# A change to a kernel

A Trainium2 kernel in raw Bass. Each change is traced through the code before it is run; then its result is given, and at the end why.

## The inputs

From the reference program:

~~~python
D_MODEL = 1024
BATCH = 1
SEQ = 512
DEPTH = 2
P_DIM = 256
D_FF = 2816
ML_HEADS = 4
ML_QK_DIM = 64
ML_V_DIM = 128
ML_CHUNK = 64
SW_Q_HEADS = 8
SW_KV_HEADS = 2
SW_HEAD_DIM = 64
WINDOW = 128
REL_BUCKETS = 32
REL_MAX_DIST = 128
EPS = 1e-6
ML_QK_W = ML_HEADS * ML_QK_DIM
ML_V_W = ML_HEADS * ML_V_DIM
SW_Q_W = SW_Q_HEADS * SW_HEAD_DIM
SW_KV_W = SW_KV_HEADS * SW_HEAD_DIM
SPLITS = (ML_QK_W, ML_QK_W, ML_V_W, ML_V_W, ML_HEADS, ML_HEADS, SW_Q_W, SW_KV_W, SW_KV_W, D_MODEL, D_MODEL)
D_IN = 2 * ML_QK_W + 2 * ML_V_W + 2 * ML_HEADS + SW_Q_W + 2 * SW_KV_W + 2 * D_MODEL
CHUNK = 128
D_MIX = D_MODEL
GMLP_HEADS = 4
GMLP_HEAD_DIM = 64
GMLP_W = GMLP_HEADS * GMLP_HEAD_DIM
SSD_HEADS = 6
SSD_HEAD_DIM = 64
SSD_W = SSD_HEADS * SSD_HEAD_DIM
SSD_GROUPS = 2
SSD_STATE = 64
SSD_CONV = 4
SSD_XBC = SSD_W + 2 * SSD_GROUPS * SSD_STATE
MLA_HEADS = 6
MLA_NOPE = 64
MLA_ROPE = 32
MLA_V = 64
MLA_W = MLA_HEADS * MLA_V
MLA_Q_RANK = 384
MLA_KV_RANK = 256
ROPE_BASE = 10000.0
def setup_inputs(seed=0):
    out = dict(first_inputs(seed))
    for name, value in second_inputs(seed + 1).items():
        if name != "x":
            out[name + "_2"] = value
    return out
def setup_inputs(seed=0):
    import zlib
    import numpy as np
    out = dict(_drawn_inputs(seed))
    spreads = {}
    factors = {'b_igate': 64.0,
     'q_norm': 6.9,
     'k_norm': 5.016,
     'sinks': 8.0,
     'ple_norm': 3.348,
     'norm_mix_g_2': 3.145,
     'gmlp_v_norm_g_2': 8.0,
     'gmlp_b_s_2': 8.0,
     'ssd_conv_b_2': 3.773,
     'ssd_norm_g_2': 18.49,
     'mla_q_norm_g_2': 8.0,
     'mla_kv_norm_g_2': 8.0,
     'norm_mlp_g_2': 2.956,
     'final_norm_g_2': 7.833,
     'ssd_d_2': 8.0}
    for name, (base, spread) in spreads.items():
        noise = np.random.default_rng([zlib.crc32(name.encode()), seed]).standard_normal(out[name].shape)
        drawn = base * np.exp(spread * noise) if base else spread * noise
        out[name] = __import__('jax').numpy.asarray(drawn.astype(out[name].dtype))
    for name, factor in factors.items():
        out[name] = (out[name] * factor).astype(out[name].dtype)
    return out
~~~

## The kernel

This version passes the check below. Parts that the changes do not touch are left out, as marked.

~~~python
from contextlib import ExitStack
import concourse.bass as bass
from concourse import mybir
F32 = mybir.dt.float32
F32R = mybir.dt.float32r
BF16 = mybir.dt.bfloat16
ALU = mybir.AluOpType
ACT = mybir.ActivationFunctionType
AX = mybir.AxisListType
P = 128
S = 512
D = 1024
KT = D // P
# ... lines 14 to 18 left out
ML_H = 4
# ... lines 20 to 46 left out
S2_IN, S2_QB, S2_KVB, S2_OUT, S2_MLP = 0, 18, 21, 24, 32
T2_IN, T2_QB, T2_KVB, T2_OUT, T2_MLP = 0, 18, 24, 31, 39
ORDER2 = [0, 1, 2, 3, 7, 8, 9, 10, 11, 12, 13, 14, 15, 16, 17, 4, 5, 6]
U_DT, U_C, U_Z = 9, 10, 15
R_FFN1, R_MIX, R_FFN2, R_PLE, R_MLOUT, R_QN, R_KN, R1 = 0, 8, 16, 24, 32, 36, 37, 38
Q_MIX, Q_MLP, Q_CQ, Q_CKV, Q_SSD, Q_GV, Q_CB, Q_CW, R2 = 0, 8, 16, 19, 21, 24, 26, 31, 51
# ... lines 53 to 59 stand in the diff
class Block1:
    base_slab, slabs, base_tile, tiles = 0, B1_SLABS, 0, B1_TILES
    norms, base_norm = 4, 0
class Block2:
    base_slab, slabs = 2 * B1_SLABS, B2_SLABS
    base_tile, tiles = 2 * B1_TILES, B2_TILES
# ... lines 66 to 68 left out
def at(layer, per_layer, const, i=None, step=0):
    e = const if layer is None else layer * per_layer + const
    return e if i is None else e + i * step
def program(nc, a):
    ctx = ExitStack()
    with ctx:
        cursor = [16512]
        def place(name, shape, dt=F32, offset=None):
            size = 2 if dt == BF16 else 4
            for n in shape[1:]:
                size *= n
            if offset is None:
                offset = cursor[0]
                cursor[0] += (size + 31) // 32 * 32
            return nc.alloc_sbuf_tensor_at(name, shape, dt, offset=offset)
        def sem(name):
            return ctx.enter_context(nc.semaphore(name))
        p2 = place("p2", [P, 2 * R2 + KT])
        small = place("small", [P, 64])
        g_first = small[:, 48:48 + KT]
        d_skip_now = place("d_skip_now", [P, 3])
        dt_now = place("dt_now", [SSD_H, 2])
        b_gate_now = place("b_gate_now", [ML_H, 2])
        pick = place("pick", [P, SSD_H], F32R)
        sinks_now = place("sinks_now", [P, SW_H])
        p1 = place("p1", [P, 2 * R1])
        assert cursor[0] <= 9 * 2048, cursor[0]
        cursor[0] = 9 * 2048
        x_sb = place("x_sb", [P, KT, S])
        xh = place("xh", [P, KT, S], F32R)
        xl = place("xl", [P, KT, S], F32R)
        raw = [place(f"raw{n}", [P, SLAB]) for n in range(RAW_SLOTS)]
        wh = [place(f"wh{n}", [P, SLAB], F32R) for n in range(SPLIT_SLOTS)]
        wl = [place(f"wl{n}", [P, SLAB], F32R) for n in range(SPLIT_SLOTS)]
        tmp_all = place("tmp_all", [P, 4, S])
        tmp = [tmp_all[:, n, :] for n in range(4)]
        p_tok = tmp_all[:, 0:2, :].rearrange("p a (b c) -> p (a b) c", b=2)
        rstd = place("rstd", [P, S])
        rows_hl = place("rows_hl", [P, S], F32R, offset=cursor[0])
        acc = place("acc", [P, S])
        var = place("var", [P, S])
# ... lines 110 to 124 stand in the diff
        pth = place("pth", [P, 2, S], F32R, offset=bias_at)
        ptl = place("ptl", [P, 2, S], F32R, offset=bias_at + 4096)
        rope = place("rope", [P, S], offset=bias_at)
        region = cursor[0]
        assert region % 2048 == 0
        def at_kb(name, kb, shape, dt=F32):
            return place(name, shape, dt, offset=region + int(kb * 1024))
# ... lines 132 to 134 left out
        rows1 = at_kb("rows1", 16, [R1, 2, P])
# ... lines 136 to 140 left out
        toep = place("toep", [P, TOEP], offset=bias_at)
        proj = at_kb("proj", 0, [P, 18, S])
        hah = at_kb("hah", 0, [P, ML_H, S], F32R)
        hal = at_kb("hal", 8, [P, ML_H, S], F32R)
# ... lines 145 to 148 left out
        num_sb = at_kb("num_sb", 50, [P, ML_H, S])
# ... lines 150 to 154 left out
        ml_rows = [at_kb(f"ml_row{n}", 68 + 2 * n, [ML_H, S]) for n in range(4)]
        ml_rows += [at_kb(f"ml_row{4 + n}", 58 + 2 * n, [ML_H, S]) for n in range(5)]
# ... lines 157 to 183 left out
        sd_p = [at_kb("sd_p0", 82, [P, 1280]), place("sd_p1", [P, 1280], offset=bias_at + 2048)]
# ... lines 185 to 193 left out
        assert region + 88 * 1024 <= nc.sbuf_usable_end, (region + 88 * 1024, nc.sbuf_usable_end)
        ident = const[:, C_IDENT:C_IDENT + P]
        mask_qs = const[:, C_MQS:C_MQS + P]
        mask_sq = const[:, C_MSQ:C_MSQ + P]
        tri_st = const[:, C_TRI:C_TRI + P]
        bank = [ctx.enter_context(nc.psum_tensor(f"bank{n}", [P, S], F32)) for n in range(4)]
        mb = ctx.enter_context(nc.psum_tensor("mb", [P, 4, S], F32))
        B4, B5, B6, B7 = (mb[:, n, :] for n in range(4))
        scratch = nc.dram_tensor("toeplitz_rows", [SW_H, P, TOEP], F32, kind="Internal").ap()
# ... lines 203 to 209 stand in the diff
            lg_ready lg_read mx_ready ex_ready share_ready pn_ready pt_ready pt_copied o_ready o_done
            sig_done mixed_ready p_landed p_turned pt_split sg_done half_read ple_added kr_landed
            gv_squared gv_ss gv_inv gv_rs gv_normed gv_turned gv_copied ws_landed ws_turned ws_copied
            gm_psum gm_done conv_done conv_silu z_silu xs_turned xs_copied
            dt_pre dt_log dt_rows_done dcol_turned dcol_copied cb_ready cb_copied abc_ready abc_copied sw_ready
# ... lines 215 to 217 left out
            fin_squared fin_y fin_turned fin_copied fin_scaled stored""".split()
# ... lines 219 to 223 left out
        def tiles_out(B, L, t, i=None, step=0):
            return at(L, B.tiles, B.base_tile + t + 1 + TILE_BANKS, i, step)
        def tiles_in(B, L, t, i=None, step=0):
# ... lines 227 to 233 left out
        def _(sp):
# ... lines 235 to 250 left out
            def ffn(L, wi, wo, n, with_p=False):
# ... lines 252 to 256 left out
                for half in range(2):
# ... lines 258 to 261 left out
                    if with_p and half == 0:
                        need = sp.lower_val(at(L, 2 * FT, 2 * FT))
                        sp.dma_start(p_tok, a["p"][bass.ds(L, 1), 0].rearrange("l (t p) c -> p (l t) c", p=P))\
                          .wait_op(s.hidden_ready, need, "sem-ge").then_inc(s.p_landed, 16)
                    for q in range(8, FT // 2):
                        load(Block1, L, n0 + q, as3(2, S), rows2c(wo, L, q * 2 * P, half * S))
            with sp.Fori(0, 2) as L:
# ... lines 269 to 273 left out
                with nc.allow_non_contiguous_dma("eight columns and parameters of a few bytes"):
                    need = sp.lower_val(L + 1)
                    sp.dma_start(gate_raw[:], cols(a["w_in"], L, GATE_COL, 8)).wait_op(s.gate_split, need, "sem-ge")\
                      .then_inc(s.gate_landed, 16)
# ... lines 278 to 280 left out
                sp.dma_start(sinks_now[:], a["sinks"][bass.ds(L, 1), :].to_broadcast([P, SW_H])).then_inc(s.small_landed, 16)
# ... lines 282 to 300 left out
            with sp.Fori(0, 2) as L:
# ... lines 302 to 305 left out
                for u, tile in enumerate(ORDER2):
                    if u == 4:
# ... lines 308 to 312 left out
                        with nc.allow_non_contiguous_dma("parameters of a few bytes"):
# ... lines 314 to 316 left out
                            for half in range(2):
                                skip = a["ssd_d_2"][bass.ds(L, 1), :].rearrange("l (i two) -> l two i", two=2)[:, half, :]
                                sp.dma_start(d_skip_now[half * 64:half * 64 + 64], skip.to_broadcast([64, 3]))\
# ... lines 320 to 367 left out
        def _(gp):
# ... lines 369 to 374 left out
            gp.sem_inc(s.gate_split, 1)
            gp.wait_ge(s.setup_rel, 2 * 16)
            gp.drain()
            gp.tensor_copy(rel_wide[:], rel[:, :, None].to_broadcast([33, SW_H, TOEP_REP])).then_inc(s.consts_ready, 1)
# ... lines 379 to 388 left out
        def _(pe):
# ... lines 390 to 395 left out
            def three(out, ah, al, bh, bl, first, last, new=False):
                one = pe.matmul(out, ah, bh, start=first, stop=False)
                if new:
                    one.then_inc(s.slab_used, 1)
                pe.matmul(out, ah, bl, start=False, stop=False)
                return pe.matmul(out, al, bh, start=False, stop=last)
# ... lines 402 to 424 left out
            def sum_squares(B, L, k):
                pe.wait_ge(s.ss_ready, half_no(B, L, k, 1))
                pe.matmul(B4, ones[:], acc[:], start=True, stop=True).then_inc(s.ss_psum, 1)
            def first_units(B, L, n, t, k, sum_early=False):
                ready = xl_wait(B, L, k)
                for half in range(2):
                    if half and not sum_early:
                        sum_squares(B, L, k)
                    for u in range(4):
# ... lines 434 to 438 left out
                        for kt in range(4 * half, 4 * half + 4):
# ... lines 440 to 442 left out
                            last = three(out, h[:, c:c + P], l[:, c:c + P], xh[:, kt, :], xl[:, kt, :], kt == 0,
# ... lines 444 to 448 left out
            def picked(h):
                return pick[64:96 + SSD_H, h:h + 1].to_broadcast([32 + SSD_H, P])
            def turn(out, in_, k=P):
                if k == P:
                    return pe.transpose(out, in_, ident)
                return pe.matmul(out, in_, const[0:k, C_IDENT:C_IDENT + k], start=True, stop=True)
            x_banks = [b[:] for b in bank] + [B4, B5, B6, B7]
# ... lines 456 to 466 left out
            for l in range(2):
                turn(B4[:, l * R1:(l + 1) * R1], rows1[:, l, :], R1)
                turn(B4[:, 2 * R1 + l * R2:2 * R1 + (l + 1) * R2], rows2[:, l, :], R2)
            turn(B4[:, 2 * R1 + 2 * R2:2 * R1 + 2 * R2 + KT], rows3[:], KT).then_inc(s.setup_t, 1)
            pe.wait_ge(s.consts_ready, 2)
            pe.wait_ge(s.setup_copied, X_ORDER.index(5) + 1)
            pe.matmul(B5[:, 0:TOEP], rel_wide[:].rearrange("k h r -> k (h r)"), onehot[:], start=True, stop=True)\
              .then_inc(s.rel_psum, 1)
            pe.wait_ge(s.setup_copied, 6)
            def ffn(L, k, n, t, wh_count):
                first_units(Block1, L, n, t, k)
                with pe.Fori(1, FT // 2) as i:
                    for u in range(4):
                        unit(Block1, L, n + u, t + u, xh, xl, i, 4)
                for half in range(2):
                    n0, t0 = n + 2 * FT + half * (FT // 2), t + 2 * FT + 4 * half
                    def down(q, i=None):
                        take_slab(Block1, L, n0 + q, i, 4)
                        h, l = wh[(n0 + q) % SPLIT_SLOTS], wl[(n0 + q) % SPLIT_SLOTS]
                        if half == 0:
                            pe.wait_ge(s.hidden_ready, at(L, 2 * FT, wh_count + 2 * q + 2, i, 8))
                        for kk_ in range(2):
                            kt = 2 * q + kk_ if i is None else i * 8 + (2 * q + kk_)
                            first, end = i is None and q == 0 and kk_ == 0, q == FT // 2 - 1 and kk_ == 1
                            for d in range(4):
# ... lines 492 to 495 left out
                                last = three(out, h[:, c:c + P], l[:, c:c + P], hh[:, kt, :], hl[:, kt, :], first, end,
# ... lines 497 to 506 left out
                            pe.wait_ge(s.p_landed, at(L, 16, 16))
                            for c in range(2):
                                for m in range(NT):
                                    last = turn(mb[:, c, m * P:(m + 1) * P], p_tok[:, m, c * P:(c + 1) * P])
                            last.then_inc(s.p_turned, 1)
            def mlstm(L):
# ... lines 513 to 523 stand in the diff
                    last.then_inc(s.v_turned, 1)
# ... lines 525 to 530 stand in the diff
                for u in range(13, 15):
                    more_in(L, u)
                pe.wait_ge(s.ml_rows_done, at(L, 1, 1))
                for t in range(NT):
                    last = turn(B5[:, ML_H * t:ML_H * t + ML_H], ml_rows[5][:, t * P:(t + 1) * P], ML_H)
                last.then_inc(s.c_turned, 1)
                more_in(L, 15)
                pe.wait_ge(s.emt_done, at(L, 1, 1))
                pe.wait_ge(s.rows_split, at(L, 1, 1))
                def minus_m(pair):
# ... lines 541 to 549 left out
                    else:
                        pe.matmul(B4, sel4[:], var[0:ML_H, :], start=True, stop=True).then_inc(s.bc_ready, 1)
                def scores(pair, j):
                    if j == 0:
                        pe.wait_ge(s.w_ready, at(L, 16, 8 * pair + 8))
                    elif j == 1 and pair:
                        pe.wait_ge(s.num_sq, at(L, ML_H, 2 * pair))
# ... lines 557 to 573 left out
                for pair in range(2):
# ... lines 575 to 583 left out
                    if pair:
                        for j in range(NT):
                            for h in range(ML_H):
                                o = ML_OFF[j]
                                last = pe.matmul(B5[32 * h:32 * h + 32, j * P:S], ones[:, 0:32], ml_p[h][:, o:o + S - j * P],
# ... lines 589 to 592 left out
                pe.wait_ge(s.num_sq, at(L, ML_H, ML_H))
                for h in range(ML_H):
                    last = pe.matmul(B7[32 * h:32 * h + 32, :], ones[:, 0:32], tmp[h][:], start=True, stop=True)
                last.then_inc(s.ml_ss, 1)
            def more_in(L, u):
                unit(Block1, L, S_IN + u, T_IN + u, xh, xl)
            def gate_unit(L, g, half=None):
                n, t = S_GATE + g, T_GATE + g
                if half is None:
                    unit(Block1, L, n, t, xh, xl)
# ... lines 603 to 607 left out
                for kt in range(4 * half, 4 * half + 4):
                    c = kt * P
                    last = three(bank[(Block1.base_tile + t) % TILE_BANKS][:], h[:, c:c + P], l[:, c:c + P], xh[:, kt, :],
                                 xl[:, kt, :], kt == 0, kt == KT - 1, new=kt == 0)
# ... lines 612 to 616 left out
            def swa(L):
                pe.wait_ge(s.qk_squared, at(L, 1, 1))
                for u, sel in ((0, C_SEL0), (4, C_SELK), (1, C_SEL), (2, C_SEL), (3, C_SEL)):
                    r = 32 * (u % 4)
                    last = pe.matmul(B6[r:r + 32, :], const[:, sel:sel + 32], qk_sq[:, u, :], start=u < 4, stop=u > 0)
# ... lines 622 to 625 left out
                for h in range(ML_H):
                    rows = slice(32 * h, 32 * h + 32)
                    pe.matmul(mb[:, h, :], const[rows, C_IDENT + 32 * h:C_IDENT + 32 * h + 1].to_broadcast([32, P]), acc[rows, :],
                              start=True, stop=True).then_inc(s.ml_bc, 1)
                gate_unit(L, 8)
                def root_broadcast(n):
                    u, r = QK_ORDER[n], 32 * (QK_ORDER[n] % 4)
                    back = C_BACKK if u == 4 else C_BACK
                    pe.matmul(mb[:, QK_BANK[n], :], const[r:r + 32, back:back + P], var[r:r + 32, :], start=True, stop=True)\
                      .then_inc(s.qk_bc, 1)
                pe.wait_ge(s.qk_rs, at(L, 1, 1))
                pe.wait_ge(s.ml_bc_read, at(L, ML_H, ML_H))
# ... lines 638 to 806 left out
            def ssd(L):
# ... lines 808 to 836 left out
                pe.wait_ge(s.rows_split, at(L, 1, 3))
# ... lines 838 to 876 left out
            def mla(L):
# ... lines 878 to 968 left out
                for part in range(2):
                    if part:
                        pe.wait_ge(s.ao_done, at(L, 3, 3))
                    for u in range(4):
# ... lines 973 to 978 left out
                        for kt in range(5, KT) if part else range(5):
                            c = kt * P
                            last = three(out, w[:, c:c + P], wlow[:, c:c + P], xh[:, kt, :], xl[:, kt, :], kt == 0,
# ... lines 982 to 986 left out
            for L in range(2):
# ... lines 988 to 992 left out
                for j in range(4, KT):
                    unit(B, L, S2_OUT + j, T2_OUT + j, xh, xl)
                for half in range(2):
# ... lines 996 to 998 left out
                    with pe.Fori(1 - half, HALF2 // 4) as i:
                        for u in range(4):
                            unit(B, L, n0 + u, t0 + u, xh, xl, i, 4)
                    for dh in range(2):
                        n1, t1 = n0 + HALF2 + 8 * dh, t0 + HALF2 + 4 * dh
                        def down(q, i=None):
                            take_slab(B, L, n1 + q, i, 4)
                            h, l = wh[(n1 + q) % SPLIT_SLOTS], wl[(n1 + q) % SPLIT_SLOTS]
                            if dh == 0:
                                pe.wait_ge(s.hidden_ready,
                                           at(L, FT2, 4 * FT + half * HALF2 + 2 * q + 2, i, 8))
                            for kk_ in range(2):
                                kt = 2 * q + kk_ if i is None else i * 8 + (2 * q + kk_)
                                first, end = i is None and q == 0 and kk_ == 0, q == 7 and kk_ == 1
                                for d in range(4):
# ... lines 1014 to 1017 left out
                                    last = three(out, h[:, c:c + P], l[:, c:c + P], hh[:, kt, :], hl[:, kt, :],
# ... lines 1019 to 1037 left out
            for t in range(NT):
                last = pe.matmul(mb[:, 0, t:t + 1], acc[:, t * P:(t + 1) * P], ones[:, 0:1], start=True, stop=True)
            last.then_inc(s.ss_psum, 1)
        @block.scalar
        def _(act):
            def round_hi(B, L, n, i=None, step=0):
# ... lines 1044 to 1052 left out
                act.activation(wh[n % SPLIT_SLOTS][:], raw[n % RAW_SLOTS][:], ACT.Copy).then_inc(s.hi_ready, 1)
# ... lines 1054 to 1057 left out
            def square_half(B, L, k, half):
# ... lines 1059 to 1061 left out
                act.activation(tmp_all[:], x_sb[:, 4 * half:4 * half + 4, :], ACT.Square).then_inc(s.sq_ready, 1)
            def norm(B, L, k, n):
# ... lines 1064 to 1069 left out
                act.activation(rstd[:], var[:], ACT.Sqrt).then_inc(s.rstd_ready, 1)
                if n is not None:
                    ahead(B, L, n + 1, 3)
            def ffn(L, k, n, t, silu0):
                norm(Block1, L, k, n)
                def pair(f, i=None):
                    act.wait_ge(s.tile_evacuated, tiles_out(Block1, L, t + 2 * f, i, 4))
                    act.activation(tmp[f % 2][:], tmp[f % 2][:], ACT.Silu).then_inc(s.silu_done, 1)
# ... lines 1078 to 1083 left out
                        round_hi(Block1, L, n + 2 * f + 1 + AHEAD, i, 4)
                n0 = n + 2 * FT
                with act.Fori(0, 3) as i:
                    ahead(Block1, L, n0, 4, i, 4)
                square_half(Block1, L, k + 1, 0)
                with act.Fori(3, 5) as i:
# ... lines 1090 to 1095 stand in the diff
                act.wait_ge(s.gate_pre, at(L, 1, 1))
                act.activation(e1[:], fp[:], ACT.Abs)
                act.drain()
                act.activation(e2[:], e1[:], ACT.Exp, scale=-1.0)
                act.drain()
                act.activation(e1[:], e2[:], ACT.Ln, bias=1.0).then_inc(s.log1p, 1)
                ahead(Block1, L, S_IN + 12, 3)
                act.wait_ge(s.ml_rows_done, at(L, 1, 1))
                act.activation(var[0:ML_H, :], ml_rows[7][:], ACT.Exp, scale=-1.0).then_inc(s.emt_done, 1)
                ahead(Block1, L, S_IN + 15, 1)
                def weights(h):
                    act.wait_ge(s.bc_copied, at(L, ML_H, h + 1))
# ... lines 1108 to 1120 left out
                for pair in range(2):
# ... lines 1122 to 1125 left out
                    for h in range(2 * pair, 2 * pair + 2):
                        act.wait_ge(s.head_done, at(L, ML_H, h + 1))
# ... lines 1128 to 1131 left out
                act.activation(acc[:], B5, ACT.Abs).then_inc(s.abs_done, 1)
                ahead(Block1, L, S_GATE + 5, 1)
            def swa(L):
# ... lines 1135 to 1138 left out
                act.activation(acc[:], acc[:], ACT.Sqrt).then_inc(s.ml_rs, 1)
                act.wait_ge(s.qk_inv, at(L, 1, 1))
                act.activation(var[:], var[:], ACT.Sqrt).then_inc(s.qk_rs, 1)
                act.wait_ge(s.ml_bc_read, at(L, ML_H, ML_H))
                act.activation(hah[:], num_sb[:], ACT.Copy).then_inc(s.ha_rounded, 1)
                ahead(Block1, L, S_GATE + 8, 1)
                gates(L, 0)
                for b in range(8):
# ... lines 1147 to 1156 left out
                    for i in range(SW_G):
                        last = act.activation(lg[:, b % 2, i, lo:2 * P], lg[:, b % 2, i, lo:2 * P], ACT.Copy,
# ... lines 1159 to 1161 left out
            def gates(L, branch):
# ... lines 1163 to 1166 left out
            def gated(L):
                ahead(Block1, L, S_A + 2, 2)
                gates(L, 1)
# ... lines 1170 to 1173 left out
            def ple(L):
# ... lines 1175 to 1179 left out
                act.activation(ple_sb[:], bank[T_PLE % TILE_BANKS][:], ACT.Copy).then_inc(s.tile_evacuated, 1)
                ahead(Block1, L, S_PLE + 1, 1)
                act.wait_ge(s.inv_var, norm_no(Block1, L, 3))
                act.activation(rstd[:], var[:], ACT.Sqrt).then_inc(s.rstd_ready, 1)
# ... lines 1184 to 1198 left out
            for dst, r0, n, name in ((rows1, R_MIX, 8, "mix_norm"),
# ... lines 1200 to 1205 left out
            act.dma_start(rows1[R_MLOUT:R_MLOUT + ML_H, :, :], a["ml_out_norm"].rearrange("l h c -> h l c"))\
# ... lines 1207 to 1214 left out
            act.dma_start(const[:, P:CONSTS], a["const_pack"][:, P:CONSTS]).then_inc(s.setup_const, 16)
            act.dma_start(sel4[:], a["sel4"]).then_inc(s.setup_const, 16)
            def copy_x(j):
                act.activation(x_sb[:, j, :], x_banks[j], ACT.Copy).then_inc(s.setup_copied, 1)
# ... lines 1219 to 1255 left out
            def ssd(L):
# ... lines 1257 to 1280 left out
                def products(j):
                    c0 = 2 * P if j == 3 else 0
                    for g in range(2):
                        act.wait_ge(s.cb_ready, at(L, 8, 2 * j + g + 1 if j < 2 else 8))
                        act.activation(cb[g][j], mb[:, 2 + g, c0:c0 + S - j * P], ACT.Copy).then_inc(s.cb_copied, 1)
# ... lines 1286 to 1309 left out
            def mla(L):
# ... lines 1311 to 1325 left out
                for t in range(NT):
                    n = T2_KVB + 3 + t
                    act.wait_ge(s.tile_ready, tiles_in(Block2, L, n))
                    act.activation(v_tok[:, t, :, 0:64],
                                   bank[(Block2.base_tile + n) % TILE_BANKS][:, 0:6 * 64].rearrange("p (h c) -> p h c", h=MLA_H),
                                   ACT.Copy, scale=small[:, 56 + t:57 + t]).then_inc(s.tile_evacuated, 1)
# ... lines 1332 to 1336 left out
                for c in range(NT * MLA_H):
# ... lines 1338 to 1346 left out
                    if c == 10:
                        act.wait_ge(s.y_scaled, at(L, 1, 1))
                        act.activation(xh[:, 2:5, :], tmp_all[:, 1:4, :], ACT.Copy).then_inc(s.y_rounded, 1)
# ... lines 1350 to 1371 left out
            for j in range(4):
                act.activation(y_sb[0][:, j, :], x_sb[:, j, :], ACT.Copy, scale=last_gain(j)).then_inc(s.fin_y, 1)
            act.wait_ge(s.ss_ready, half_no(Last, None, 0, 0))
            for j in range(4, KT):
                act.wait_ge(s.tile_evacuated, tiles_out(Block2, 1, T2_MLP + 2 * (HALF2 + 8) - KT + j))
                act.activation(tmp[j - 4][:], x_sb[:, j, :], ACT.Square).then_inc(s.fin_squared, 1)
                act.activation(y_sb[1][:, j - 4, :], x_sb[:, j, :], ACT.Copy, scale=last_gain(j)).then_inc(s.fin_y, 1)
# ... lines 1379 to 1381 left out
            for t in range(NT):
                act.wait_ge(s.fin_turned, NT + t + 1)
                act.activation(out_tok[:, t, S:2 * S], bank[t][:], ACT.Copy, scale=small[:, 4 + t:5 + t]).then_inc(s.fin_scaled, 1)
        @block.vector
        def _(dve):
            def split(hi, lo, src):
                dve.tensor_copy(hi, src)
                dve.drain()
                return dve.tensor_tensor(lo, src, hi.bitcast(F32), ALU.subtract)
# ... lines 1391 to 1399 left out
            def split_rows(rows, n, sign):
# ... lines 1401 to 1403 left out
                dve.scalar_tensor_tensor(out=lo, in0=rows, scalar=sign, in1=hi.bitcast(F32), op0=ALU.mult, op1=ALU.subtract)\
                   .then_inc(s.rows_split, 1)
            def x_times_gain(j, g):
                x = x_sb[:, j, :]
                dve.tensor_scalar(xh[:, j, :], x, g[:, j:j + 1], None, ALU.mult)
                dve.drain()
                dve.scalar_tensor_tensor(out=xl[:, j, :], in0=x, scalar=g[:, j:j + 1],
                                         in1=xh[:, j, :].bitcast(F32), op0=ALU.mult, op1=ALU.subtract)\
                   .then_inc(s.xl_ready, 1)
            def sum_half(B, L, k, half):
# ... lines 1414 to 1416 left out
                last = dve.tensor_tensor((acc, var)[half][:], tmp[0][:], tmp[1][:], ALU.add)
                if half:
                    dve.drain()
                    last = dve.tensor_tensor(acc[:], acc[:], var[:], ALU.add)
# ... lines 1421 to 1427 left out
            def norm(B, L, k, g):
# ... lines 1429 to 1437 left out
                invert(var[:], B4, 1.0 / D).then_inc(s.inv_var, 1)
            def scaled_tile(B, L, k, t, out, i=None, step=0, rows=(0, P), inc=1):
                dve.wait_ge(s.rstd_ready, norm_no(B, L, k))
                return read_tile(B, L, t, out, rstd, i, step, rows, inc)
            def add_x(B, L, t, j, scale=1.0, inc=1):
                dve.wait_ge(s.tile_ready, tiles_in(B, L, t))
                dve.scalar_tensor_tensor(out=x_sb[:, j, :], in0=bank[(B.base_tile + t) % TILE_BANKS][:], scalar=scale,
                                         in1=x_sb[:, j, :], op0=ALU.mult, op1=ALU.add).then_inc(s.tile_evacuated, inc)
# ... lines 1446 to 1451 left out
            dve.tensor_copy(p1[:], B4[:, 0:2 * R1])
            dve.tensor_copy(p2[:], B4[:, 2 * R1:2 * R1 + 2 * R2 + KT])
            dve.wait_ge(s.rel_psum, 1)
            dve.tensor_scalar(toep[:], B5[:, 0:TOEP], -1.0, None, ALU.mult).then_inc(s.toep_row, 1)
# ... lines 1456 to 1458 left out
            def ffn(L, k, g, g_next, t, silu0):
                norm(Block1, L, k, g)
                def pair(f, i=None):
# ... lines 1462 to 1465 left out
                    dve.wait_ge(s.silu_done, at(L, 2 * FT, silu0 + f + 1, i, 2))
# ... lines 1467 to 1469 left out
                    split(hh[:, j, :], hl[:, j, :], us[:]).then_inc(s.hidden_ready, 1)
# ... lines 1471 to 1473 left out
                if k == 2:
                    dve.wait_ge(s.p_turned, at(L, 1, 1))
                    for c in range(2):
                        last = split(pth[:, c, :], ptl[:, c, :], mb[:, c, :])
# ... lines 1478 to 1481 left out
                        first_half(Block1, L, k + 1, g_next)
            def mlstm(L):
                fp, ig, e1, e2, fc, cc, mm, mt, lf = ml_rows
                if L == 0:
                    dve.wait_ge(s.setup_const, 2 * 16)
# ... lines 1487 to 1494 stand in the diff
                def v_copy(t):
                    dve.wait_ge(s.v_turned, at(L, 5, t + 1))
                    dve.tensor_copy(mv_tok[:, t, :], mb[:, (t + 1) % 4, :]).then_inc(s.v_copied, 1)
                for t in range(3):
                    v_copy(t)
                dve.drain()
                dve.tensor_scalar(lf[:], fp[:], 0.0, None, ALU.min)
                dve.drain()
                dve.wait_ge(s.log1p, at(L, 1, 1))
                dve.tensor_tensor(lf[:], lf[:], e1[:], ALU.subtract)
                dve.drain()
                dve.tensor_tensor_scan(fc[:], ones[0:ML_H, 0:1].to_broadcast([ML_H, S]), lf[:], 0.0, ALU.mult, ALU.add)
                dve.drain()
                dve.tensor_tensor(cc[:], ig[:], fc[:], ALU.subtract)
# ... lines 1509 to 1511 left out
                dve.tensor_tensor(mt[:], mm[:], fc[:], ALU.add).then_inc(s.ml_rows_done, 1)
                split_rows(mm[:], ML_H, -1.0)
# ... lines 1514 to 1517 left out
                dve.tensor_copy(c_col[:].rearrange("p t h -> p (t h)"), B5[:, 0:NT * ML_H]).then_inc(s.c_copied, 1)
                more_in(L, 15)
                def minus_m(h):
                    dve.wait_ge(s.bc_ready, at(L, ML_H + 1, h + 1))
                    row = mb[:, h % 2, :].rearrange("p (t q) -> p t q", t=NT)
                    dve.tensor_tensor(neg_md[h % 2][:].rearrange("p (t q) -> p t q", t=NT), row,
                                      mask_sq[:, None, :].to_broadcast([P, NT, P]), ALU.add).then_inc(s.bc_copied, 1)
# ... lines 1525 to 1537 left out
                for pair in range(2):
# ... lines 1539 to 1548 left out
                    for h in range(2 * pair, 2 * pair + 2):
                        dve.wait_ge(s.pv_done, at(L, 5, h + 1))
                        dve.scalar_tensor_tensor(out=num_sb[:, h, :], in0=mb[:, 2 + h % 2, :],
                                                 scalar=p1[:, L * R1 + R_MLOUT + h:L * R1 + R_MLOUT + h + 1],
# ... lines 1553 to 1556 left out
                dve.wait_ge(s.bc_ready, at(L, ML_H + 1, ML_H + 1))
                dve.tensor_tensor(acc[:], acc[:], B4, ALU.max)
                dve.drain()
                dve.scalar_tensor_tensor(out=acc[:], in0=acc[:], scalar=EPS, in1=acc[:], op0=ALU.mult, op1=ALU.mult)
# ... lines 1561 to 1564 left out
                dve.scalar_tensor_tensor(out=acc[:], in0=B7, scalar=1.0 / P, in1=acc[:], op0=ALU.mult, op1=ALU.add)
                dve.drain()
                dve.reciprocal(acc[:], acc[:]).then_inc(s.ml_inv, 1)
# ... lines 1568 to 1574 left out
            def swa(L):
                dve.wait_ge(s.qk_ss, at(L, 1, 1))
                dve.tensor_scalar(var[:], B6, 1.0 / 64, EPS, ALU.mult, ALU.add).then_inc(s.qk_read, 1)
                dve.drain()
                dve.reciprocal(var[:], var[:]).then_inc(s.qk_inv, 1)
                dve.tensor_scalar(small[:, 0:1], p1[:, L * R1 + R_QN:L * R1 + R_QN + 1], -0.125, None, ALU.mult)
                gate_tile(L, 7)
                for h in range(ML_H):
                    dve.wait_ge(s.ml_bc, at(L, ML_H, h + 1))
                    dve.tensor_tensor(num_sb[:, h, :], num_sb[:, h, :], mb[:, h, :], ALU.mult).then_inc(s.ml_bc_read, 1)
                gate_tile(L, 8)
                for n, u in enumerate(QK_ORDER):
                    gain = small[:, 0:1] if u < 4 else p1[:, L * R1 + R_KN:L * R1 + R_KN + 1]
                    dve.wait_ge(s.qk_bc, at(L, 5, n + 1))
                    dve.scalar_tensor_tensor(out=proj[:, 12 + u, :], in0=proj[:, 12 + u, :], scalar=gain,
# ... lines 1590 to 1624 left out
                for b in range(8):
# ... lines 1626 to 1644 left out
                    split(hbh[:, 2 * g:2 * g + 2, n * P:(n + 1) * P], hbl[:, 2 * g:2 * g + 2, n * P:(n + 1) * P], src)\
                        .then_inc(s.o_done, 1)
            def gated(L):
                for j in range(4, KT):
                    a_tile(L, j)
                for j in range(KT):
# ... lines 1651 to 1656 left out
                    split(mh[:, j, :], ml[:, j, :], ga[:]).then_inc(s.mixed_ready, 1)
                for j in range(KT):
                    add_x(Block1, L, T_OUT + j, j)
                    if j == 3:
                        first_half(Block1, L, 2, p1[:, L * R1 + R_FFN2:L * R1 + R_FFN2 + KT])
            def ple(L):
                norm(Block1, L, 3, p1[:, L * R1 + R_PLE:L * R1 + R_PLE + KT])
                def gate_tile(j):
                    scaled_tile(Block1, L, 3, T_PLE + 1 + j, gate_sg[:, j, :], inc=2 if j == KT - 1 else 1)
                def gated_embedding(j):
# ... lines 1667 to 1670 left out
                    last = dve.tensor_tensor(x_sb[:, j, :], x_sb[:, j, :], ple, ALU.add)
# ... lines 1672 to 1678 left out
                g_next = p2[:, Q_MIX:Q_MIX + KT] if L else p1[:, R1 + R_FFN1:R1 + R_FFN1 + KT]
# ... lines 1680 to 1685 left out
                for j in range(4, KT):
                    if j < KT - 1:
                        gate_tile(j + 1)
                    gated_embedding(j)
            for L in range(2):
                ffn(L, 0, p1[:, R1 + R_FFN1:R1 + R_FFN1 + KT] if L else g_first, p1[:, L * R1 + R_MIX:L * R1 + R_MIX + KT], T_FFN1, 0)
# ... lines 1692 to 1698 stand in the diff
                dve.wait_ge(s.toep_in, at(L, 16, 16))
                swa(L)
                gated(L)
                ffn(L, 2, p1[:, L * R1 + R_FFN2:L * R1 + R_FFN2 + KT], p1[:, L * R1 + R_PLE:L * R1 + R_PLE + KT], T_FFN2, FT)
                ple(L)
            def more_in2(L, u):
# ... lines 1705 to 1721 left out
            def gmlp(L):
# ... lines 1723 to 1727 left out
                invert(tmp[0][:], B4, 1.0 / (2 * P)).then_inc(s.gv_inv, 1)
                dve.wait_ge(s.ws_turned, at(L, 1, 1))
                dve.tensor_tensor(ws_t[:], B7.rearrange("p (h t) -> p h t", h=4),
                                  tri_st[:, None, :].to_broadcast([P, 4, P]), ALU.mult).then_inc(s.ws_copied, 1)
# ... lines 1732 to 1757 left out
            def query_scale(L):
                dve.wait_ge(s.c_rs, at(L, 1, 1))
                dve.scalar_tensor_tensor(out=acc[:], in0=tmp[3][:], scalar=-MLA_SCALE, in1=rope[:], op0=ALU.mult, op1=ALU.mult)
                dve.drain()
            def query(L, h):
                read_tile(Block2, L, T2_QB + h, q_all[h][:], acc)
            def ssd(L):
# ... lines 1765 to 1776 left out
                dve.scalar_tensor_tensor(out=var[0:SSD_H, :], in0=pre, scalar=0.0, in1=e1, op0=ALU.max, op1=ALU.add)
                dve.tensor_scalar(small[0:SSD_H, 2:3], small[0:SSD_H, 1:2], -1.0, None, ALU.mult)
                dve.drain()
                dve.tensor_scalar(tmp[0][0:SSD_H, :], var[0:SSD_H, :], small[0:SSD_H, 2:3], None, ALU.mult)
                dve.drain()
                dve.tensor_tensor_scan(acc[0:SSD_H, :], ones[0:SSD_H, 0:1].to_broadcast([SSD_H, S]), tmp[0][0:SSD_H, :], 0.0,
                                       ALU.mult, ALU.add).then_inc(s.dt_rows_done, 1)
                dve.drain()
                split_rows(acc[0:SSD_H, :], SSD_H, 1.0)
                more_in2(L, U_C + 1)
                dve.wait_ge(s.dcol_turned, at(L, 1, 1))
                dve.tensor_scalar(a_col[:].rearrange("p t h -> p (t h)"), B5[:, 0:NT * SSD_H], -1.0, None, ALU.mult)
                dve.tensor_copy(dt_col[:].rearrange("p t h -> p (t h)"), B5[:, 64:64 + NT * SSD_H]).then_inc(s.dcol_copied, 1)
                dve.drain()
                def decays(h):
                    dve.wait_ge(s.abc_ready, at(L, SSD_H, h + 1))
                    dve.tensor_tensor(tmp[h % 2][:].rearrange("p (t q) -> p t q", t=NT),
                                      mb[:, h % 2, :].rearrange("p (t q) -> p t q", t=NT),
                                      mask_sq[:, None, :].to_broadcast([P, NT, P]), ALU.add).then_inc(s.abc_copied, 1)
# ... lines 1796 to 1860 left out
            def mla(L):
# ... lines 1862 to 1870 left out
                for i in range(3):
# ... lines 1872 to 1874 left out
                    dve.tensor_tensor(k_all[0:64, 2 * i, :], src[0:64, :], var[0:64, :], ALU.mult)
                    dve.tensor_tensor(k_all[0:64, 2 * i + 1, :], src[64:P, :], var[64:P, :], ALU.mult)\
# ... lines 1877 to 1889 left out
                def scan_split():
                    dve.wait_ge(s.y_rounded, at(L, 1, 1))
                    dve.tensor_tensor(xl[:, 2:5, :], tmp_all[:, 1:4, :], xh[:, 2:5, :].bitcast(F32), ALU.subtract)\
                       .then_inc(s.ssd_done, 1)
                def head_scaled(h):
# ... lines 1895 to 1899 left out
                    dve.tensor_tensor(o_tok[:, :, h * 64:h * 64 + 64], head[:, :, 0:64],
                                      share[:, :, None].to_broadcast([P, NT, 64]), ALU.mult).then_inc(s.ao_scaled, 1)
                def pair_split(i):
                    dve.wait_ge(s.ot_ready, at(L, 3, i + 1))
                    split(xh[:, 5 + i, :], xl[:, 5 + i, :], mb[:, 3, :]).then_inc(s.ao_done, 1)
# ... lines 1905 to 1907 left out
                for c in range(blocks):
# ... lines 1909 to 1914 left out
                    if c in (8, 16):
                        k = c // 8 - 1
                        split(xh[:, k, :], xl[:, k, :], proj2[:, k, :]).then_inc(s.ssd_done, 1)
# ... lines 1918 to 1923 left out
            for L in range(2):
# ... lines 1925 to 1937 left out
                for half in range(2):
                    t0 = T2_MLP + half * (HALF2 + 8)
                    with dve.Fori(0, HALF2 // 4) as i:
                        for f in range(4):
# ... lines 1942 to 1947 left out
                            split(hh[:, j, :], hl[:, j, :], tb[:]).then_inc(s.hidden_ready, 1)
# ... lines 1949 to 1952 left out
            def more_squares(j):
                dve.wait_ge(s.fin_squared, j - 3)
                last = dve.tensor_tensor(acc[:], acc[:], tmp[j - 4][:], ALU.add)
# ... lines 1956 to 1975 left out
def constants(np):
    pack = np.zeros((P, CONSTS), np.float32)
    r = np.arange(P)
    pack[:, C_IDENT:C_IDENT + P] = np.eye(P)
    for half in range(2):
# ... lines 1981 to 1986 stand in the diff
    pack[:, C_MQS:C_MQS + P] = np.where(r[None, :] <= r[:, None], 0.0, NEG)
    pack[:, C_MSQ:C_MSQ + P] = np.where(r[None, :] >= r[:, None], 0.0, NEG)
    for h in range(SSD_H):
        pack[h::32, C_PICK + h] = 1.0
    pack[:, C_TRI:C_TRI + P] = r[None, :] >= r[:, None]
# ... lines 1992 to 2002 left out
    return {"const_pack": pack, "sel4": sel4, "onehot": onehot, "rope_pack": rope}
# ... lines 2004 to 2023 left out
~~~

## The check

Each version is built for the chip and then run in the instruction-level simulator with its race detector on. The run must end, and the outputs must be finite and agree with the reference within bounds. A version can fail by a data race, a semaphore race, a deadlock, NaN or inf, wrong values, a read of memory that it has not written, or a refusal by the build. The simulator fills memory that was never written with NaN and refuses most reads of bytes that still belong to an earlier tile. The race detector takes semaphore waits and drains, with what follows from them, as order. Queue order serves between TensorE's matmuls and transposes, except in the row-tile case below; on another engine it does not order a compute instruction's write after an earlier compute instruction's read, whatever the distance. It also counts as data races, when nothing orders them, two engines on one PSUM bank and 32-partition quadrant, reads included; two matmuls from different row tiles of one tiling mode into one bank and quadrant; and two Pool instructions in which different Q7 cores both read or both write the same 16 partitions, the cores being counted from each operand's start partition. A wait on an engine's compute instruction covers its earlier compute instructions. Most reads of SBUF or PSUM bytes last written under another tensor's name are refused, padding included.

## Change 1, to the kernel above

~~~diff
--- before.py
+++ after.py
@@ -53,7 +53,7 @@
 C_IDENT, C_ROT, C_KEYS, C_BACKK, C_MQS, C_MSQ, C_TRI, C_BACK = [P * n for n in range(8)]
 C_PICK = C_ROT
 C_SEL = C_ROT + MLA_D
-C_SEL0, C_SELK = C_KEYS, C_KEYS + 32
+C_SEL0, C_SELK, C_GATES = C_KEYS, C_KEYS + 32, C_KEYS + 64
 CONSTS = 8 * P
 TOEP = 384
 TOEP_REP = P // SW_H
@@ -110,15 +110,14 @@
         const = place("const", [P, CONSTS])
         ones = place("ones", [P, P])
         union = cursor[0]
-        gate_h = place("gate_h", [P, 2, KT, ML_H], F32R)
-        gate_l = place("gate_l", [P, 2, KT, ML_H], F32R)
+        gate_w = place("gate_w", [P, KT + 3, 8])
         gate_raw = place("gate_raw", [P, KT, 8])
         sel4 = place("sel4", [ML_H, P])
         mask16 = place("mask16", [P, 2, P], BF16, offset=union)
         a_col = place("a_col", [P, NT, SSD_H], offset=union + 1024)
         dt_col = place("dt_col", [P, NT, SSD_H], offset=union + 1024 + 96)
         c_col = place("c_col", [P, NT, ML_H])
-        assert cursor[0] <= 63 * 2048 and union + 1280 <= cursor[0]
+        assert max(cursor[0], union + 1280) <= 63 * 2048
         cursor[0] = 63 * 2048
         bias_at = cursor[0]
         bias = place("bias", [P, SW_H, 2 * P])
@@ -203,7 +202,7 @@
         names = """split_done slab_used hi_ready tile_ready tile_evacuated setup_first setup_const setup_rows setup_rel
             setup_read setup_t setup_copied rel_psum toep_row toep_out toep_in consts_ready
             x_final sq_ready ss_ready ss_psum inv_var rstd_ready xl_ready
-            silu_done hidden_ready gate_landed gate_split gates_psum gate_pre log1p ml_rows_done rows_split emt_done
+            silu_done hidden_ready gate_landed gate_split gate_groups groups_copied gates_psum gate_pre log1p ml_rows_done rows_split emt_done
             v_turned v_copied c_turned c_copied bc_ready bc_copied w_ready sc_ready p_ready pv_done abs_done
             head_done num_sq ml_ss ml_inv ml_rs ml_bc ml_bc_read mo_done ha_rounded ha_ready
             qk_squared qk_ss qk_read qk_inv qk_rs qk_bc qk_bc_read kk_copied
@@ -513,11 +512,12 @@
                 pe.wait_ge(s.setup_const, 2 * 16)
                 pe.wait_ge(s.gate_split, at(L, 1, 2))
                 pe.wait_ge(s.inv_var, norm_no(Block1, L, 1))
-                gates = [b[:].rearrange("p g k c -> p (g k c)") for b in (gate_h, gate_l)]
-                for k in range(KT):
-                    last = three(B4[0:32 + ML_H, :], gates[0][:, ML_H * k:ML_H * k + 32 + ML_H],
-                                 gates[1][:, ML_H * k:ML_H * k + 32 + ML_H], xh[:, k, :], xl[:, k, :], k == 0, k == KT - 1)
-                last.then_inc(s.gates_psum, 1)
+                for i in range(2):
+                    for g in range(4):
+                        k = 2 * g + i
+                        last = pe.matmul(B4[32 * g:32 * g + 32, :], gate_w[:, k:k + 4, :].rearrange("p k c -> p (k c)"),
+                                         x_sb[:, k, :], start=i == 0, stop=i == 1)
+                last.then_inc(s.gate_groups, 1)
                 def v_turns(t):
                     for j in range(4):
                         last = turn(mb[:, (t + 1) % 4, j * P:(j + 1) * P], proj[:, 4 + j, t * P:(t + 1) * P])
@@ -525,6 +525,9 @@
                 pe.wait_ge(s.tile_evacuated, tiles_out(Block1, L, T_IN + 7))
                 for t in range(3):
                     v_turns(t)
+                pe.wait_ge(s.groups_copied, at(L, 1, 1))
+                pe.matmul(B5[0:32 + ML_H, :], const[:, C_GATES:C_GATES + 32 + ML_H], acc[:], start=True, stop=True)\
+                  .then_inc(s.gates_psum, 1)
                 more_in(L, 12)
                 pe.wait_ge(s.gate_pre, at(L, 1, 1))
                 v_turns(3)
@@ -1090,6 +1093,8 @@
                     ahead(Block1, L, n0, 4, i, 4)
                 ahead(Block1, L, n0 + 20, 2)
             def mlstm(L):
+                act.wait_ge(s.gate_groups, at(L, 1, 1))
+                act.activation(acc[:], B4, ACT.Copy).then_inc(s.groups_copied, 1)
                 act.wait_ge(s.tile_evacuated, tiles_out(Block1, L, T_IN + 11))
                 act.activation(proj[:, 8:12, :], proj[:, 8:12, :], ACT.Sigmoid).then_inc(s.mo_done, 1)
                 fp, ig, e1, e2 = ml_rows[0:4]
@@ -1487,8 +1492,8 @@
                     dve.tensor_copy(pick[:], const[:, C_PICK:C_PICK + SSD_H])
                 dve.memset(rows_hl[64:P, :].bitcast(F32), 0.0)
                 dve.wait_ge(s.gates_psum, at(L, 1, 1))
-                dve.tensor_tensor(ig[:], B4[0:ML_H, :], rstd[0:ML_H, :], ALU.mult)
-                dve.tensor_tensor(fp[:], B4[32:32 + ML_H, :], rstd[32:32 + ML_H, :], ALU.mult)
+                dve.tensor_tensor(ig[:], B5[0:ML_H, :], rstd[0:ML_H, :], ALU.mult)
+                dve.tensor_tensor(fp[:], B5[32:32 + ML_H, :], rstd[32:32 + ML_H, :], ALU.mult)
                 dve.drain()
                 dve.tensor_scalar(ig[:], ig[:], b_gate_now[:, 0:1], None, ALU.add)
                 dve.tensor_scalar(fp[:], fp[:], b_gate_now[:, 1:2], None, ALU.add).then_inc(s.gate_pre, 1)
@@ -1692,7 +1697,11 @@
                 norm(Block1, L, 1, p1[:, L * R1 + R_MIX:L * R1 + R_MIX + KT])
                 dve.wait_ge(s.small_landed, at(L, 3 * 16, 3 * 16))
                 dve.wait_ge(s.gate_landed, at(L, 16, 16))
-                split(gate_h[:], gate_l[:], gate_raw[:].rearrange("p k (g c) -> p g k c", g=2)).then_inc(s.gate_split, 1)
+                if L == 0:
+                    dve.memset(gate_w[:, KT:KT + 3, :], 0.0)
+                gain = p1[:, L * R1 + R_MIX:L * R1 + R_MIX + KT]
+                dve.tensor_tensor(gate_w[:, 0:KT, :], gate_raw[:], gain[:, :, None].to_broadcast([P, KT, 8]), ALU.mult)\
+                   .then_inc(s.gate_split, 1)
                 for u in range(12):
                     more_in(L, u)
                 mlstm(L)
@@ -1981,6 +1990,7 @@
         pack[64 * half:64 * half + 64, C_SEL + half:C_SEL + 32:2] = 1.0
         pack[64 * half:64 * half + 64, C_SEL0 + half:C_SEL0 + 32:4] = 1.0
         pack[64 * half:64 * half + 64, C_SELK + 2 + half:C_SELK + 32:4] = 1.0
+        pack[:, C_GATES + 32 * half:C_GATES + 32 * half + 4] = r[:, None] % 32 == 4 * half + r[None, 0:4]
         pack[half::32, C_BACK + 64 * half:C_BACK + 64 * half + 64] = 1.0
         pack[2 + half::32, C_BACKK + 64 * half:C_BACKK + 64 * half + 64] = 1.0
     sel4 = (np.arange(ML_H)[:, None] == r[None, :] // 32).astype(np.float32)
~~~

### Trace

1. The diff, in order.
- Constants: `C_GATES = C_KEYS + 64`, in columns 320 to 355 of `const`.
- SBUF: `gate_h` and `gate_l` become `gate_w` [P, 11, 8] F32, `gate_raw`, `sel4` and `c_col` move down, and the assert changes.
- Semaphores: `gate_groups` and `groups_copied` are added.
- PE: eight fp32 matmuls go into the four quadrants of B4. After `v_turns(0..2)`, one matmul reads `acc` and writes B5[0:36].
- ACT: B4 is copied to `acc`.
- DVE: the gate reads move from B4 to B5.
- DVE: `gate_w` gets a zero tail and the product of raw weights and gain.
- Host: selector entries are added at `C_GATES`.

2. Space and aliasing of the union. `gate_w` takes 11*8*4 = 352 bytes, `gate_raw` 352..608, `sel4` 608..1120, `c_col` 1120..1184. The old end was 1344, so the area shrinks, and the assert now covers `union + 1280`. `c_col` now lies over `dt_col` (1120..1216). `c_col` is written and used in `mlstm`, in the first loop over L, while `dt_col` is written in `ssd`, in the second. Each is rewritten under its own name before the uses shown. `mask16` (0..512) now covers `gate_w` and part of `gate_raw`. Its writer is left out, so nothing is claimed about it.

3. Preparing the weights. `dve.memset(gate_w[:, KT:KT + 3, :], 0.0)` writes blocks 8..10 and the multiply writes blocks 0..7. PE's widest slice is k = 7, blocks 7..10, all written. The memset has no increment of its own, but the next DVE instruction increments `gate_split` and a wait on it covers earlier ones. PE waits `at(L, 1, 2)`: one from Pool, one from DVE per layer, so 2 then 3. For L = 1 DVE overwrites `gate_w` after having waited on L = 0's `gates_psum`, which follows PE's reads. This closes.

4. Group matmuls. g = 0 takes k = 0 then 1, g = 1 takes 2, 3, g = 2 takes 4, 5, and g = 3 takes 6, 7. Each group has `start` at i = 0 in its own quadrant of B4. Does a start in one quadrant clear another's bits? The Trainium skill's page "PSUM — Partial Sum Buffer" puts the zero region at one bank times the quadrants written, so groups in different quadrants are independent. All use 128 contraction rows, so no two different row tiles meet. Rows 32g+0..7 hold the wanted partial sums, and rows 8..31 hold finite values from neighbouring blocks. B4's previous reader, `invert(var[:], B4, ...)`, is covered by the `inv_var` wait. The gain moves from x to the weights, and the product is the same.

5. Selector. `r % 32 == 4 * half + c` adds rows 32g + 4*half + c over g: columns 0..3 give the input gates and 32..35 the forget gates, matching the raw order `(g c)`. Whether columns 320..355 carry other constants depends on lines left out (1992 to 2002).

6. Bank B5. `v_turns(t)` writes `mb[:, (t + 1) % 4, ...]`, so t = 0 fills bank index 1, which is B5, t = 1 fills B6 and t = 2 fills B7. The new matmul then writes `B5[0:32 + ML_H, :]`. Has DVE taken `v_turns(0)` out before that? DVE runs `dve.wait_ge(s.gates_psum, at(L, 1, 1))` first and `v_copy(0)` only afterwards, and `gates_psum` comes from the new matmul. So `v_copy(0)` reads `mb[:, 1, :]` with rows 0..35 replaced by gate sums. The two writes are both TensorE in queue order and the DVE read is ordered after them. This is a certain wrong-value fault in `mv_tok[0:36, 0, :]`, with no race attached to it.

7. The buffer `acc`. ACT writes all 128 partitions: `act.activation(acc[:], B4, ACT.Copy)`. Old readers: PE's `sum_squares` read comes before `gate_groups` on PE, and DVE's sums come before `ss_ready`. What else lives in those bytes? `rows_hl = place("rows_hl", [P, S], F32R, offset=cursor[0])` takes the current cursor without advancing it, and the next line `acc = place("acc", [P, S])` takes the same cursor. The two are the same 2048 bytes per partition.

8. Uses of `rows_hl` at that moment. DVE in `mlstm` issues `dve.memset(rows_hl[64:P, :].bitcast(F32), 0.0)` before its wait on `gates_psum`. The candidates for order against ACT's write are these.
- Memset before ACT: ACT waits `gate_groups`, a PE increment. PE's waits before it are `setup_const`, `gate_split`, `inv_var` and those of the units through u = 11. DVE posts the last of these, at the latest the evacuations of earlier tiles, before the memset. None of them follows the memset.
- ACT before memset: DVE's instructions ahead of the memset are `more_in(L, 0..11)` and, at L = 0, the `setup_const` wait and the `pick` copy. Tile 11's `tile_ready` comes from PE before the group matmuls. Nothing there waits on `groups_copied` or `gates_psum`.
So DVE's write and ACT's write of partitions 64..127 have no order in either direction.

9. PE's read of the same bytes. The B5 matmul reads `acc[:]` after `groups_copied`, which ACT increments. The memset is not ordered with this read either, because DVE's next increment after it is `gate_pre`, itself behind `gates_psum`. This is a second unordered pair.

10. Consequences if a schedule is assumed. With the memset first, ACT overwrites the zeros, and the rows under `rows_hl` that `split_rows` does not refill are last written under `acc` when `picked` multiplies rows from 64 up. With the memset last, PE reads `acc` rows 64..127 last written under `rows_hl`. Either way there is a refused read, but it comes after both conflicting writes have been issued, so the conflict is met first.

11. Other waits. `gate_groups` increments once per layer and ACT waits `at(L, 1, 1)`. `groups_copied` likewise. PE's chain is groups, v turns (which wait for evacuation of tile 7), then `groups_copied`. ACT can reach its copy once PE has finished the groups, and DVE posts tile 7 before `mlstm`. No cycle appears. B5 is first read by DVE after `gates_psum`, and `v_turns(3)` into B4 comes after `gate_pre`, which follows ACT's B4 read.

12. Weighing. Two faults stand. The overwritten B5 gives wrong values at the end. The alias of `acc` and `rows_hl` puts an ACT write and a DVE memset on the same partitions with nothing between them, in layer 0 already and on every schedule. The detector reports that pair before the aliased reads and long before any output comparison. The forecast is a data race.

Verdict before the run: it fails with a data race (chance of passing: 2 in 100).

### Result

The version failed with a data race.

~~~text
RaceCondition: Single-core race (core 0)
WRITE(acc_73) without proper synchronization with prior op WRITE(rows_hl_72) which is DVE instruction #184, but this WRITE is only synchronized with DVE instructions through #178.
Prior Instruction I-16174 : DVE Memset out=[dt.float32@rows_hl_72_set+32768:[[512, 64], [1, 512]]] mode=Const constant=0 
Current Instruction I-13883 : ACT Activation wait:S[gate_groups]>=1 out=[dt.float32@acc_73_set:[[512, 128], [1, 512]]] in=[dt.float32@mb_set:[[2048, 128], [1, 512]], 0, 1, 0] func=ActivationFunctionType.Copy  update:S[groups_copied]++1
~~~

## Trying a fix

Step 8 found it: the message's prior write, DVE #184, is the `rows_hl` memset, unordered with ACT's `acc` copy behind `gate_groups>=1`; DVE order reaches only #178. The memset must follow `gates_psum`, covering step 9 too. Step 6's B5 overwrite also needs cure: B4 is free after `groups_copied`.

~~~diff
--- before.py
+++ after.py
@@ -527,5 +527,5 @@
                     v_turns(t)
                 pe.wait_ge(s.groups_copied, at(L, 1, 1))
-                pe.matmul(B5[0:32 + ML_H, :], const[:, C_GATES:C_GATES + 32 + ML_H], acc[:], start=True, stop=True)\
+                pe.matmul(B4[0:32 + ML_H, :], const[:, C_GATES:C_GATES + 32 + ML_H], acc[:], start=True, stop=True)\
                   .then_inc(s.gates_psum, 1)
                 more_in(L, 12)
@@ -1491,8 +1491,8 @@
                     dve.wait_ge(s.setup_const, 2 * 16)
                     dve.tensor_copy(pick[:], const[:, C_PICK:C_PICK + SSD_H])
+                dve.wait_ge(s.gates_psum, at(L, 1, 1))
                 dve.memset(rows_hl[64:P, :].bitcast(F32), 0.0)
-                dve.wait_ge(s.gates_psum, at(L, 1, 1))
-                dve.tensor_tensor(ig[:], B5[0:ML_H, :], rstd[0:ML_H, :], ALU.mult)
-                dve.tensor_tensor(fp[:], B5[32:32 + ML_H, :], rstd[32:32 + ML_H, :], ALU.mult)
+                dve.tensor_tensor(ig[:], B4[0:ML_H, :], rstd[0:ML_H, :], ALU.mult)
+                dve.tensor_tensor(fp[:], B4[32:32 + ML_H, :], rstd[32:32 + ML_H, :], ALU.mult)
                 dve.drain()
                 dve.tensor_scalar(ig[:], ig[:], b_gate_now[:, 0:1], None, ALU.add)
~~~

`gates_psum` follows ACT's copy and PE's read of `acc`, so the later memset is ordered after both. B4 is rewritten only after `groups_copied`, and `gate_pre` still guards `v_turns(3)`; B5 keeps the turned values. No count or space total changes. The remaining risk is a collision at `C_GATES` with left-out constants, or of `mask16` with the shifted weights. Both are judged less likely than a clean pass. Chance of passing: 80 in 100.

The patched version passed the check.

The pass confirms that the two edits together close the reported race and leave the values within bounds; it was not run on a chip. No run tested the move from B5 to B4 alone. The patch cures the fault by ordering the `rows_hl` memset after PE's read of `acc`. It gives up the memset's overlap with the wait for `gates_psum`. The group matmuls and the selector stay.

## Why change 1 failed

The rule, from the stated check, is that waits and drains, with what follows from them, order two engines, and that two names placed on the same bytes need that order as one buffer does. Before the change, the printed lines had only DVE and PE use `acc` here, with no ACT write until `abs_done`.

The second fault has its own rule: a matmul with `start=True` overwrites what it names, so values still needed there must be read out first. Before the change the gate sums stood in B4, which `v_turns(0..2)` do not touch.

A chip could be harmed too (not run). The memset may fall between ACT's write and PE's read, zeroing partitions 64 to 127, which hold the sums of k = 4 to 7.

The trace in hindsight. The forecast was right. Step 8 decided it, on the alias found in step 7, and the result confirms the missing order in the direction that the message names.

Step 10 is false in "Either way there is a refused read". A third order exists: ACT's copy, PE's read, then the memset. There PE reads `acc` under its own name and the zeros stand under `rows_hl`; the patched version fixes this very order and passes. Step 10's case with the memset first also rests on left-out lines of `split_rows`. Step 5 leaves other constants in columns 320 to 355 open; the patched version keeps the selector and passes, so nothing there spoils the checked values.

Step 6's second fault holds in the code, though no run shows it alone. The patched version lacks it, since it uses B4.

To carry over. When a change gives an existing buffer a new writer or reader, look for every tensor placed on the same bytes. For each pair of accesses of which at least one writes (in PSUM also two engines' reads in one bank and quadrant), find the waits or drains that order them, in one direction or the other; between TensorE's matmuls and transposes queue order serves, except in the row-tile case. When it overwrites part of a PSUM bank, check that the values still needed there have been read out.
